# A change to a kernel

A Trainium2 kernel in Tile. Each change is traced through the code before it is run; then its result is given, and at the end why.

## The inputs

From the reference program:

~~~python
D_MODEL = 2048
BATCH = 1
SEQ = 256
DEPTH = 2
HEAD_DIM = 128
MIX_WIDTH = D_MODEL
GDN_HEADS = MIX_WIDTH // (2 * HEAD_DIM)
GDN_WIDTH = GDN_HEADS * HEAD_DIM
LRU_WIDTH = MIX_WIDTH - GDN_WIDTH
LRU_BLOCK = HEAD_DIM
LRU_BLOCKS = LRU_WIDTH // LRU_BLOCK
FOX_HEADS = MIX_WIDTH // (2 * HEAD_DIM)
FOX_WIDTH = FOX_HEADS * HEAD_DIM
MOBA_HEADS = (MIX_WIDTH - FOX_WIDTH) // HEAD_DIM
MOBA_WIDTH = MOBA_HEADS * HEAD_DIM
CONV_WIDTH = 4
GDN_CHUNK = 64
LRU_C = 8.0
FOX_Q_BLOCK = 128
MOBA_BLOCK = 256
MOBA_TOPK = 3
MOBA_Q_CHUNK = 16
ROPE_THETA = 500000.0
ROPE_DIM = HEAD_DIM // 4
D_FF = ((8 * D_MODEL + 3 * 256 - 1) // (3 * 256)) * 256
NORM_EPS = 1e-6
N_EVEN = (DEPTH + 1) // 2
N_ODD = DEPTH // 2
AB_SIZES = (GDN_WIDTH, GDN_WIDTH, GDN_WIDTH, GDN_WIDTH, GDN_HEADS, GDN_HEADS, LRU_WIDTH, LRU_WIDTH)
AB_IN = 4 * GDN_WIDTH + 2 * GDN_HEADS + 2 * LRU_WIDTH
CD_SIZES = (FOX_WIDTH, FOX_WIDTH, FOX_WIDTH, FOX_HEADS, MOBA_WIDTH, MOBA_WIDTH, MOBA_WIDTH)
~~~

The reference program's inputs, by name, type and shape:

~~~text
x: float32 [1, 256, 2048]
ab_norm: float32 [1, 2048]
ab_w_in: float32 [1, 2048, 6160]
ab_conv_qkv: float32 [1, 4, 3072]
ab_a_log: float32 [1, 8]
ab_dt_bias: float32 [1, 8]
ab_out_norm: float32 [1, 128]
ab_lru_conv_w: float32 [1, 4, 1024]
ab_lru_conv_b: float32 [1, 1024]
ab_lru_wa: float32 [1, 8, 128, 128]
ab_lru_ba: float32 [1, 1024]
ab_lru_wx: float32 [1, 8, 128, 128]
ab_lru_bx: float32 [1, 1024]
ab_lru_lambda: float32 [1, 1024]
ab_w_out: float32 [1, 2048, 2048]
cd_norm: float32 [1, 2048]
cd_w_in: float32 [1, 2048, 6152]
cd_f_bias: float32 [1, 8]
cd_w_out: float32 [1, 2048, 2048]
ffn_norm: float32 [2, 2048]
ffn_w_gate: float32 [2, 2048, 5632]
ffn_w_up: float32 [2, 2048, 5632]
ffn_w_down: float32 [2, 5632, 2048]
final_norm: float32 [2048]
~~~

## The kernel

This version passes the check below. Parts that the changes do not touch are left out, as marked.

~~~python
import concourse.bass as bass
from concourse import mybir
from concourse.mybir import dt
F32, F32R, I32 = dt.float32, dt.float32r, dt.int32
AF = mybir.ActivationFunctionType
ALU = mybir.AluOpType
AX = mybir.AxisListType
PSUM = bass.MemoryType.PSUM
D = 2048
T = 256
NK = D // 128
NH = 8
FF = 5632
NJ = FF // 128
NB = FF // 512
EPS = 1e-6
SCALE = 128 ** -0.5
_COLS = [("n0", 16), ("n1", 16), ("n2", 16), ("n3", 16), ("cq", 96), ("cl", 32), ("clb", 8),
         ("lba", 8), ("lbx", 8), ("lam", 8), ("on", 1), ("alog", 8), ("dtb", 8), ("fb", 8)]
COL, _o = {}, 0
for _n, _w in _COLS:
    COL[_n] = (_o, _o + _w)
    _o += _w
NCOL = _o
_TABS = [("ident", 128), ("e16", 16), ("e8", 8), ("ones", 128), ("vm", 128), ("u", 128), ("mz", 128), ("mneg", 128), ("mb", 128),
         ("ml", 32), ("i16", 16), ("half", 2)]
TAB, _o = {}, 0
for _n, _w in _TABS:
    TAB[_n] = (_o, _o + _w)
    _o += _w
NTAB = _o
NTAB0 = 152
HB = 8
class Phase:
    def tile(self, *a, **k):
        return self.pool.tile(*a, **k)
def body(tc, A, out):
    nc = tc.nc
    PE, S, V, G = nc.tensor, nc.scalar, nc.vector, nc.gpsimd
    from contextlib import ExitStack
    es = ExitStack()
    pool = lambda name, bufs, **kw: es.enter_context(tc.tile_pool(name=name, bufs=bufs, **kw))
    cst = pool("cst", 1)
    res = pool("res", 1)
    wr = pool("wr", 3)
    wh = pool("wh", 4)
    wl = pool("wl", 3)
    acc = pool("acc", 4, space=PSUM)
    msp = pool("msp", 4, space=PSUM)
    mx, ogp = Phase(), Phase()
    loads, more = [0], []
    def phase(mixer):
        st = ExitStack()
        sub = lambda name, bufs: st.enter_context(tc.tile_pool(name=name, bufs=bufs))
        ogp.pool = sub("og" if mixer else "hid", 3 if mixer else 1)
        mx.pool = sub("mx" if mixer else "fx", 1)
        more[:] = [] if mixer else [1]
        return st
    def ms(shape, name):
        return msp.tile(shape, F32, tag="ms", name=name)
    h = res.tile([128, 2, D], F32, name="h")
    X = res.tile([128, NK, 2, T], F32R, name="X", tag="X")
    tab = cst.tile([128, NTAB], F32, name="tab")
    col = cst.tile([128, NCOL], F32, name="col")
    nc.sync.dma_start(col[:, 0:16], A["col"][:, 0:16])
    with tc.tile_pool(name="warm", bufs=1) as wp:
        wz = wp.tile([128, 256], F32, name="wz")
        V.memset(wz, 0.0)
        S.activation(wz[:, 0:1], wz[:, 1:2], AF.Copy)
        Pz = ms([128, 256], "Pz")
        for _ in range(11):
            PE.matmul(Pz, wz[:, 128:256], wz[:, 0:256], start=True, stop=True)
    tb = {n: tab[:, a:b] for n, (a, b) in TAB.items()}
    cl = {n: col[:, a:b] for n, (a, b) in COL.items()}
    def rsqrt(y, x, tmp):
        V.tensor_scalar(out=tmp.bitcast(I32), in0=x.bitcast(I32), scalar1=1, scalar2=None, op0=ALU.logical_shift_right)
        V.tensor_scalar(out=y.bitcast(I32), in0=tmp.bitcast(I32), scalar1=-1, scalar2=0x5F3759DF,
                        op0=ALU.mult, op1=ALU.add)
        for _ in range(3):
            V.tensor_tensor(out=tmp, in0=y, in1=y, op=ALU.mult)
            V.scalar_tensor_tensor(out=tmp, in0=tmp, scalar=-0.5, in1=x, op0=ALU.mult, op1=ALU.mult)
            V.scalar_tensor_tensor(out=y, in0=tmp, scalar=1.5, in1=y, op0=ALU.add, op1=ALU.mult)
    def log1p_exp_negabs(y, x, n, name):
        u = mx.tile([128, n], F32, name=name + "_u", tag="sm", bufs=12)
        z = mx.tile([128, n], F32, name=name + "_z", tag="sm", bufs=12)
        z2 = mx.tile([128, n], F32, name=name + "_z2", tag="sm", bufs=12)
        V.scalar_tensor_tensor(out=u, in0=x, scalar=-1.0, in1=x, op0=ALU.mult, op1=ALU.min)
        S.activation(u, u, AF.Exp)
        yield
        V.tensor_scalar_add(z, u, 2.0)
        V.reciprocal(z, z)
        V.tensor_tensor(out=z, in0=z, in1=u, op=ALU.mult)
        V.tensor_tensor(out=z2, in0=z, in1=z, op=ALU.mult)
        V.tensor_scalar(out=y, in0=z2, scalar1=2.0 / 19, scalar2=2.0 / 17, op0=ALU.mult, op1=ALU.add)
        for c in (15, 13, 11, 9, 7, 5, 3, 1):
            V.tensor_tensor(out=y, in0=y, in1=z2, op=ALU.mult)
            V.tensor_scalar_add(y, y, 2.0 / c)
        V.tensor_tensor(out=y, in0=y, in1=z, op=ALU.mult)
    tasks, done = [], set()
    count = [0]
    def start(gen, pace=2):
        if next(gen, tasks) is not tasks:
            tasks.append([count[0], gen, pace])
    def step(t):
        tasks.remove(t)
        if next(t[1], tasks) is not tasks:
            tasks.append([count[0], *t[1:]])
    def run(gen):
        while True:
            try:
                next(gen)
            except StopIteration as e:
                return e.value
    def need(what):
        while what not in done:
            step(tasks[0])
    def finish():
        while tasks:
            step(tasks[0])
    def tick():
        count[0] += 1
        n = 0
        for t in list(tasks):
            if count[0] - t[0] >= t[2] and n < 2:
                step(t)
                n += 1
    def load(src):
        loads[0] += 1
        if more and loads[0] % 4 == 0:
            raw = mx.tile([128, 1024], F32, name="raw4", tag="raw4", bufs=1)
        else:
            raw = wr.tile([128, 1024], F32, name="raw")
        nc.sync.dma_start(raw, src)
        return raw
    def split(raw):
        hi = wh.tile([128, 1024], F32R, name="whi")
        lo = wl.tile([128, 1024], F32R, name="wlo")
        S.copy(hi, raw)
        V.tensor_sub(lo, raw, hi.bitcast(F32))
        return hi, lo
    def unit(src):
        return split(load(src))
    def wstat(src, wide=False, mid=None):
        n = 2 if wide else 1
        P = acc.tile([128, n, T], F32, name="Pw", tag="acc")
        for u in range(2):
            hi, lo = (t.rearrange("p (k n) -> p k n", n=128) for t in unit(src[u]))
            for kk in range(8):
                k = 8 * u + kk
                if wide:
                    PE.matmul(P.rearrange("p a b -> p (a b)"), hi[:, kk], X[:, k].rearrange("p a b -> p (a b)"),
                              start=k == 0, stop=False)
                else:
                    PE.matmul(P[:, 0], hi[:, kk], X[:, k, 0], start=k == 0, stop=False)
                    PE.matmul(P[:, 0], hi[:, kk], X[:, k, 1], start=False, stop=False)
                PE.matmul(P[:, 0], lo[:, kk], X[:, k, 0], start=False, stop=k == NK - 1)
            if u == 1 and mid:
                mid()
            tick()
        return P if wide else P[:, 0]
    def first(srcs, w):
        xt = ogp.tile([128, NK, T], F32, name="xt", tag="og")
        Ps = [ms([128, T], "Pw") for _ in srcs]
        for q in range(4):
            ks, c = slice(4 * q, 4 * q + 4), slice(q % 2 * 512, q % 2 * 512 + 512)
            nc.sync.dma_start(xt[:, ks], A["xt"][:, ks])
            if q % 2 == 0:
                ws = [(wr.tile([128, 1024], F32, name="raw"), wh.tile([128, 1024], F32R, name="whi"),
                       wl.tile([128, 1024], F32R, name="wlo")) for _ in srcs]
            for i, (raw, _, _) in enumerate(ws):
                nc.sync.dma_start(raw[:, c], srcs[i][q // 2][:, c])
            if q == 0:
                nc.sync.dma_start(tab[:, 0:NTAB0], A["tab"][:, 0:NTAB0])
                nc.sync.dma_start(col[:, 16:], A["col"][:, 16:])
            for k in range(4 * q, 4 * q + 4):
                S.activation(X[:, k, 0], xt[:, k], AF.Copy, scale=w[:, k:k + 1])
                V.scalar_tensor_tensor(out=X[:, k, 1], in0=xt[:, k], scalar=w[:, k:k + 1], in1=X[:, k, 0].bitcast(F32),
                                       op0=ALU.mult, op1=ALU.subtract)
            for P, (raw, hi, lo) in zip(Ps, ws):
                S.copy(hi[:, c], raw[:, c])
                V.tensor_sub(lo[:, c], raw[:, c], hi[:, c].bitcast(F32))
                hi, lo = (t.rearrange("p (k n) -> p k n", n=128) for t in (hi, lo))
                for k in range(4 * q, 4 * q + 4):
                    PE.matmul(P, hi[:, k % 8], X[:, k, 0], start=k == 0, stop=False)
                    PE.matmul(P, hi[:, k % 8], X[:, k, 1], start=False, stop=False)
                    PE.matmul(P, lo[:, k % 8], X[:, k, 0], start=False, stop=k == NK - 1)
        return Ps
    def scaled(P, name, scale=1.0, tag="t1", bufs=5):
        a = mx.tile([128, T], F32, name=name, tag=tag, bufs=bufs)
        S.copy(a, P[:, 1])
        V.tensor_tensor(out=a, in0=P[:, 0], in1=a, op=ALU.add)
        if scale == 1.0:
            V.tensor_tensor(out=a, in0=a, in1=nrm["rb"], op=ALU.mult)
        else:
            V.scalar_tensor_tensor(out=a, in0=a, scalar=scale, in1=nrm["rb"], op0=ALU.mult, op1=ALU.mult)
        return a
    def xstat(xk, srcs, tail=0):
        Ps = [acc.tile([128, 512], F32, name=f"Px{t}", tag="acc") for t in range(2)]
        n = len(srcs) * 2
        held = []
        for u, src in enumerate(srcs):
            w = [t.rearrange("p (k n) -> p k n", n=512) for t in unit(src)]
            held.append((u, w))
            if u < len(srcs) - tail:
                todo, held = [(u, w, (0, 1))], []
            elif u < len(srcs) - 1:
                continue
            else:
                todo = [(*x, (t,)) for t in range(2) for x in held]
            for u1, (hi, lo), tt in todo:
                for kk in range(2):
                    k = 2 * u1 + kk
                    x = xk(k)
                    for t in tt:
                        ts = slice(t * 128, (t + 1) * 128)
                        PE.matmul(Ps[t], x[:, 0, ts], hi[:, kk], start=k == 0, stop=False)
                        PE.matmul(Ps[t], x[:, 0, ts], lo[:, kk], start=False, stop=False)
                        PE.matmul(Ps[t], x[:, 1, ts], hi[:, kk], start=False, stop=k == n - 1)
            tick()
        return Ps
    ssp = res.tile([128, 2, 4], F32, name="ssp")
    nrm = {}
    def sumsq(g, *ts):
        for t in ts or range(2):
            j = mx.tile([128, 512], F32, name="junk", tag="t2", bufs=4)
            S.activation(j, h[:, t, g * 512:(g + 1) * 512], AF.Square, accum_out=ssp[:, t, g:g + 1])
    def to_x(g, w, late=False):
        if late:
            yield
        for kt in range(4 * g, 4 * g + 4):
            P = ms([128, T], "Pt")
            for t in range(2):
                PE.transpose(P[:, t * 128:(t + 1) * 128], h[:, t, kt * 128:(kt + 1) * 128], tb["ident"])
            S.activation(X[:, kt, 0], P, AF.Copy, scale=w[:, kt:kt + 1])
            V.scalar_tensor_tensor(out=X[:, kt, 1], in0=P, scalar=w[:, kt:kt + 1], in1=X[:, kt, 0].bitcast(F32),
                                   op0=ALU.mult, op1=ALU.subtract)
    def rstd():
        x = mx.tile([128, 2], F32, name="rx", tag="sm", bufs=12)
        tmp = mx.tile([128, 2], F32, name="rt", tag="sm", bufs=12)
        rs = res.tile([128, 2], F32, name="rs", tag="rs", bufs=2)
        V.tensor_reduce(out=x, in_=ssp, axis=AX.X, op=ALU.add)
        V.tensor_scalar(out=x, in0=x, scalar1=1.0 / D, scalar2=EPS, op0=ALU.mult, op1=ALU.add)
        rsqrt(rs, x, tmp)
        nrm["rs"] = rs
    def rstd_rows():
        rs = nrm["rs"]
        dg = mx.tile([128, 2, 128], F32, name="dg", tag="t1", bufs=5)
        P = ms([128, 2, 128], "Prb")
        for t in range(2):
            V.tensor_scalar_mul(dg[:, t], tb["ident"], rs[:, t:t + 1])
            PE.matmul(P[:, t], tb["ones"], dg[:, t], start=True, stop=True)
        rb = res.tile([128, T], F32, name="rb", tag="rb", bufs=1)
        S.copy(rb, P.rearrange("p a b -> p (a b)"))
        nrm["rb"] = rb
    def out_proj(xk, srcs4, then=None, tail=0):
        for g in range(4):
            Ps = xstat(xk, srcs4(g), tail if g == 3 else 0)
            for t in range(2):
                hs = h[:, t, g * 512:(g + 1) * 512]
                V.tensor_tensor(out=hs, in0=Ps[t], in1=hs, op=ALU.add)
            if then:
                then(g)
    def norm_then(w):
        def f(g):
            sumsq(g)
            start(to_x(g, w, late=True))
            if g == 3:
                finish()
        return f
    def total(a, b, name):
        t = mx.tile([128, 1024], F32, name=name, tag="T", bufs=3)
        V.tensor_tensor(out=t, in0=a, in1=b, op=ALU.add)
        hi = mx.tile([128, 1024], F32R, name="thi", tag="thi", bufs=2)
        lo = mx.tile([128, 1024], F32R, name="tlo", tag="tlo", bufs=2)
        S.copy(hi, t)
        V.tensor_sub(lo, t, hi.bitcast(F32))
        return t, (hi, lo)
    def combine(x4):
        f = mx.tile([128, 4, T], F32, name="cf", tag="cf", bufs=1)
        c = mx.tile([128, 4, 2, 128], F32, name="cc4", tag="cc4", bufs=1)
        r = mx.tile([128, 2, 4, 2, 128], F32R, name="comb", tag="comb", bufs=2)
        V.tensor_tensor(out=f, in0=x4[:, :, 0].bitcast(F32), in1=x4[:, :, 1].bitcast(F32), op=ALU.add)
        a11, a21, a12, a22 = (f[:, 2 * j:2 * j + 2, t * 128:(t + 1) * 128] for j in range(2) for t in range(2))
        for i, (x, y) in enumerate(((a21, a22), (a21, a11), (a22, c[:, 1]), (a12, c[:, 2]))):
            V.tensor_tensor(out=c[:, i], in0=x, in1=y, op=ALU.subtract)
        S.copy(r[:, 0], c)
        V.tensor_tensor(out=r[:, 1], in0=c, in1=r[:, 0].bitcast(F32), op=ALU.subtract)
        return r
    class Bank:
        def __init__(self, t, n):
            self.t, self.n, self.i = t, n, 0
        def add(self, A, B):
            hi, lo = (t.rearrange("p (k n) -> p k n", n=512) for t in B)
            for kk in range(2):
                xh, xl = A(kk)
                PE.matmul(self.t, xh, hi[:, kk], start=self.i == kk == 0, stop=False)
                PE.matmul(self.t, xh, lo[:, kk], start=False, stop=False)
                PE.matmul(self.t, xl, hi[:, kk], start=False, stop=kk == 1 and self.i == self.n - 1)
            self.i += 1
    def block(src, x, comb, nd, hooks, tail=0):
        plain = [(i, u) for m in range(nd) if m not in comb for u in (2 * m, 2 * m + 1) for i in range(2)]
        n, ns = len(plain) // 2, len(comb)
        F = [[Bank(acc.tile([128, 512], F32, name=f"F{t}{i}", tag="acc"), n + (ns if t * i == 0 else 0)) for i in range(2)]
             for t in range(2)]
        M = [Bank(ms([128, 512], f"M{j}"), ns) for j in range(4)]
        def xs(k, t):
            return [x(k)[:, j, t * 128:(t + 1) * 128] for j in range(2)]
        def seven(m):
            c = comb[m]()
            cx = lambda i: lambda kk: [c[:, j, i, kk] for j in range(2)]
            q = lambda j, t: lambda kk: xs(4 * m + 2 * j + kk, t)
            b11 = load(src(0, 2 * m))
            M[0].add(q(0, 0), split(b11))
            yield
            b12 = load(src(1, 2 * m))
            t, w = total(b11, b12, "T1")
            M[1].add(cx(0), w)
            yield
            b22 = load(src(1, 2 * m + 1))
            F[0][1].add(cx(3), split(b22))
            yield
            M[3].add(cx(1), total(b12, b22, "T3")[1])
            yield
            t, w = total(t, b22, "T2")
            M[2].add(cx(2), w)
            yield
            b21 = load(src(0, 2 * m + 1))
            F[0][0].add(q(1, 0), split(b21))
            yield
            F[1][0].add(q(1, 1), total(t, b21, "T4")[1])
            yield
        def ends():
            c1, v, w5, w7 = (mx.tile([128, 512], F32, name=f"e{i}", tag=f"e{i}", bufs=1) for i in range(4))
            S.copy(c1, M[0].t)
            for o, a, b, op in ((v, M[2], c1, ALU.subtract), (w5, M[1], v, ALU.add), (v, M[3], v, ALU.add), (w7, M[3], w5, ALU.add)):
                V.tensor_tensor(out=o, in0=a.t, in1=b, op=op)
            return [[c1, w5], [v, w7]]
        sevens = [s for m in comb for s in [seven(m)] for _ in range(7)]
        lead, trail = 2, 3 if nd > 3 else 2
        gaps = max(len(plain) - lead - trail, 1)
        held, e, k = [], None, 0
        for j, (i, u) in enumerate(plain):
            if j in hooks:
                hooks[j]()
            w = unit(src(i, u))
            held.append((i, u, w))
            if j < len(plain) - tail:
                todo, held = [(*held[0], (0, 1))], []
            elif j < len(plain) - 1:
                continue
            else:
                todo = [(*y, (t,)) for t in range(2) for y in held]
            for i1, u1, w1, tt in todo:
                for t in tt:
                    F[t][i1].add(lambda kk: xs(2 * u1 + kk, t), w1)
            tick()
            while k < len(sevens) and k < (j - lead + 2) * len(sevens) // gaps:
                next(sevens[k])
                k += 1
                if k == len(sevens):
                    e = ends()
        return [[y.t for y in f] for f in F], e
    def ffn(L, then, fin=None):
        gu, dn = A[f"gu{L}"], A[f"dn{L}"]
        todo, cx, ch = [], {}, {}
        def turn():
            hid, j, t, a = todo.pop(0)
            P = ms([128, 4, 128], "Ph")
            for i in range(4):
                PE.transpose(P[:, i], a[:, i * 128:(i + 1) * 128], tb["ident"])
            d = hid[:, 4 * j:4 * j + 4, :, t * 128:(t + 1) * 128]
            S.copy(d[:, :, 0], P)
            V.tensor_tensor(out=d[:, :, 1], in0=P, in1=d[:, :, 0].bitcast(F32), op=ALU.subtract)
        b = 0
        for piece in (4, 4, 3):
            hid = ogp.tile([128, 16, 2, T], F32R, name="hid", tag="hid")
            for j in range(piece):
                hooks = {2: turn, 3: turn} if todo else {}
                if b == 0:
                    hooks[1] = lambda: cx.update({0: combine(X[:, 0:4])})
                    hooks[8] = rstd
                if j == 1:
                    hooks[5] = lambda: ch.update({0: combine(hid[:, 0:4])})
                F, e = block(lambda i, u: gu[b, u, i], lambda k: X[:, k], {0: lambda: cx[0]}, 4, hooks)
                a = [mx.tile([128, 512], F32, name=f"fa{t}", tag="fa", bufs=4) for t in range(2)]
                for t in range(2):
                    r = nrm["rs"][:, t:t + 1]
                    V.tensor_tensor(out=a[t], in0=F[t][0], in1=e[t][0], op=(ALU.add, ALU.subtract)[t])
                    S.activation(a[t], a[t], AF.Silu, scale=r)
                for t in range(2):
                    r = nrm["rs"][:, t:t + 1]
                    V.tensor_tensor(out=e[t][1], in0=F[t][1], in1=e[t][1], op=ALU.add)
                    V.scalar_tensor_tensor(out=a[t], in0=e[t][1], scalar=r, in1=a[t], op0=ALU.mult, op1=ALU.mult)
                    todo.append((hid, j, t, a[t]))
                b += 1
            u0 = 2 * (b - piece)
            for p in range(2):
                end = b == NB and p == 1
                F, e = block(lambda i, u: dn[2 * p + i, u0 + u], lambda k: hid[:, k], {0: lambda: ch[0]}, piece,
                             {2: turn, 3: turn} if todo else {}, 3 if end and fin else 0)
                hs = [[h[:, t, (2 * p + i) * 512:(2 * p + i + 1) * 512] for i in range(2)] for t in range(2)]
                for t in range(2):
                    for i in range(2):
                        V.tensor_tensor(out=e[t][i], in0=hs[t][i], in1=e[t][i], op=ALU.subtract if t > i else ALU.add)
                for t in range(2):
                    for i in range(2):
                        V.tensor_tensor(out=hs[t][i], in0=F[t][i], in1=e[t][i], op=ALU.add)
                    if end and fin:
                        fin(t)
                if b == NB and not (end and fin):
                    then(2 * p)
                    then(2 * p + 1)
    def small_proj(src, n):
        raw = mx.tile([128, NK, n], F32, name="sraw", tag="t1", bufs=5)
        nc.sync.dma_start(raw, src)
        w = mx.tile([128, NK, 2, n], F32R, name="sw2", tag="t2", bufs=4)
        S.copy(w[:, :, 0], raw)
        V.tensor_sub(w[:, :, 1], raw, w[:, :, 0].bitcast(F32))
        P = ms([2 * n, 2 * T], "Ps")
        for k in range(NK):
            PE.matmul(P, w[:, k].rearrange("p a b -> p (a b)"), X[:, k].rearrange("p a b -> p (a b)"),
                      start=k == 0, stop=k == NK - 1)
        sp = mx.tile([2 * n, 2, T], F32, name="sp", tag="t2", bufs=4)
        S.copy(sp.rearrange("p a b -> p (a b)"), P)
        yield
        Q = ms([128, 2, n], "Psq")
        e = tb[f"e{n}"][0:2 * n]
        for t in range(2):
            for i in range(2):
                PE.matmul(Q[:, t], sp[:, i, t * 128:(t + 1) * 128], e, start=i == 0, stop=i == 1)
        o = mx.tile([128, 2, n], F32, name="so", tag="so", bufs=1)
        for t in range(2):
            V.tensor_scalar_mul(o[:, t], Q[:, t], nrm["rs"][:, t:t + 1])
        return o
    def conv(P, w, bias=None):
        x = mx.tile([128, T], F32, name="cx", tag="cx", bufs=1)
        V.tensor_tensor(out=x, in0=P, in1=nrm["rb"], op=ALU.mult)
        c = mx.tile([128, T], F32, name="cv", tag="cv", bufs=4)
        if bias is None:
            S.activation(c, x, AF.Copy, scale=w[:, 3:4])
        else:
            S.activation(c, x, AF.Identity, scale=w[:, 3:4], bias=bias)
        for i in range(1, 4):
            V.scalar_tensor_tensor(out=c[:, i:], in0=x[:, 0:T - i], scalar=w[:, 3 - i:4 - i], in1=c[:, i:],
                                   op0=ALU.mult, op1=ALU.add)
        return c
    def mixer0():
        W = A["w0w"]
        beta = mx.tile([128, 2, NH], F32, name="beta")
        gg = mx.tile([128, 2, NH], F32, name="gg")
        eG = mx.tile([128, 2, 2, NH], F32, name="eG")
        neG = mx.tile([128, NH], F32, name="neG")
        def gates():
            yield
            ba = yield from small_proj(A["w0s"], 16)
            S.activation(beta, ba[:, :, 0:NH], AF.Sigmoid)
            ea = mx.tile([128, NH], F32, name="ea")
            S.activation(ea, cl["alog"], AF.Exp)
            xa = mx.tile([128, 2, NH], F32, name="xa", tag="sm", bufs=12)
            for t in range(2):
                V.tensor_tensor(out=xa[:, t], in0=ba[:, t, NH:], in1=cl["dtb"], op=ALU.add)
            xaf, ggf = (t.rearrange("p a b -> p (a b)") for t in (xa, gg))
            yield from log1p_exp_negabs(ggf, xaf, 16, "sp")
            V.scalar_tensor_tensor(out=ggf, in0=xaf, scalar=0.0, in1=ggf, op0=ALU.max, op1=ALU.add)
            for t in range(2):
                V.scalar_tensor_tensor(out=gg[:, t], in0=gg[:, t], scalar=-1.0, in1=ea, op0=ALU.mult, op1=ALU.mult)
            for _ in range(3):
                yield
            Pc = ms([128, 2, 16], "Pcum")
            PE.matmul(Pc[:, 0], tb["u"], ggf, start=True, stop=True)
            PE.matmul(Pc[:, 1], tb["vm"], ggf, start=True, stop=True)
            S.activation(eG.rearrange("p a b c -> p a (b c)"), Pc, AF.Exp)
            V.tensor_scalar_mul(neG, eG[:, 0, 1], -1.0)
            done.add("gates")
        c8 = mx.tile([128, 8], F32, name="c8")
        def lru_rate():
            nl = mx.tile([128, 16], F32, name="nl", tag="nl", bufs=1)[:, 0:8]
            V.tensor_scalar_mul(nl, cl["lam"], -1.0)
            yield from log1p_exp_negabs(c8, nl, 8, "sl")
            V.scalar_tensor_tensor(out=c8, in0=nl, scalar=0.0, in1=c8, op0=ALU.max, op1=ALU.add)
            V.tensor_scalar_mul(c8, c8, 8.0)
            done.add("rate")
        lsc = []
        HS = mx.tile([128, 8, T], F32, name="HS", tag="hs", bufs=1)
        def lru_tile(n, P, lw):
            R, XI = lsc[0][:, 0], lsc[0][:, 1]
            xc = conv(P, cl["cl"][:, 4 * n:4 * n + 4], cl["clb"][:, n:n + 1])
            yield
            Pg = ms([128, 2, T], "Pgate")
            PE.matmul(Pg[:, 0], lw[:, 0], xc, start=True, stop=True)
            PE.matmul(Pg[:, 1], lw[:, 1], xc, start=True, stop=True)
            S.activation(R[:, n], Pg[:, 0], AF.Sigmoid, bias=cl["lba"][:, n:n + 1])
            S.activation(XI[:, n], Pg[:, 1], AF.Sigmoid, bias=cl["lbx"][:, n:n + 1])
            V.tensor_scalar_mul(R[:, n], R[:, n], c8[:, n:n + 1])
            V.tensor_tensor(out=XI[:, n], in0=XI[:, n], in1=xc, op=ALU.mult)
            done.add(f"lru{n}")
        def lru_scan():
            while not all(f"lru{n}" in done for n in range(8)):
                yield
            yield
            R, XI = lsc[0][:, 0], lsc[0][:, 1]
            halves = [(slice(None), slice(None), slice(a, a + 128)) for a in (0, 128)]
            for b in halves:
                S.activation(HS[b], R[b], AF.Tanh)
                yield
            for b in halves:
                S.activation(R[b], R[b], AF.Exp, scale=-1.0)
                yield
            for n in range(0, 10, 2):
                if n < 8:
                    a2 = mx.tile([128, 2, T], F32, name="a2", tag="t2", bufs=4)
                    S.activation(a2, R[:, n:n + 2], AF.Square)
                if n:
                    V.scalar_tensor_tensor(out=HS[:, n - 2:n], in0=b2, scalar=1.0, in1=HS[:, n - 2:n], op0=ALU.add, op1=ALU.mult)
                b2 = a2
                yield
            for b in halves:
                S.activation(HS[b], HS[b], AF.Sqrt)
                yield
            for n in range(0, 10, 2):
                if n < 8:
                    V.tensor_tensor(out=XI[:, n:n + 2], in0=XI[:, n:n + 2], in1=HS[:, n:n + 2], op=ALU.mult)
                if n:
                    for m in (n - 2, n - 1):
                        V.tensor_tensor_scan(out=HS[:, m], data0=R[:, m], data1=XI[:, m], initial=0.0,
                                             op0=ALU.mult, op1=ALU.add)
                        done.add(f"hs{m}")
                yield
        heads, mats, cols = {}, {}, {}
        def head_conv(hd, i, P, dst):
            c = conv(P, cl["cq"][:, 4 * (8 * i + hd):4 * (8 * i + hd) + 4])
            if dst is None:
                S.activation(c, c, AF.Silu)
                return c
            for ch in range(2):
                S.activation(dst[ch], c[:, ch * 128:(ch + 1) * 128], AF.Silu)
        def head_task(hd, qk, c):
            gr, hh = divmod(hd, 4)
            while "gates" not in done:
                yield
            sq = mx.tile([128, 2, 2, 128], F32, name="sq", tag="t2", bufs=4)
            vg = mx.tile([128, 2, 128], F32, name="vg", tag="t1", bufs=5)
            for ch in range(2):
                S.activation(sq[:, ch], qk[ch], AF.Square)
                V.tensor_scalar_mul(vg[:, ch], tb["vm"], gg[:, ch, hd:hd + 1])
            yield
            Pss = ms([128, 2, 2], "Pss")
            for ch in range(2):
                for which in range(2):
                    PE.matmul(Pss[:, which, ch:ch + 1], sq[:, ch, which], tb["ones"][:, 0:1], start=True, stop=True)
            Pd = ms([128, 2, 128], "Pd")
            for ch in range(2):
                PE.matmul(Pd[:, ch], vg[:, ch], tb["u"], start=True, stop=True)
            dec = mx.tile([128, 2, 128], F32, name="dec", tag="t1", bufs=5)
            S.activation(dec, Pd, AF.Exp)
            V.tensor_tensor(out=dec, in0=dec, in1=tb["u"].unsqueeze(1).to_broadcast([128, 2, 128]), op=ALU.mult)
            x = mx.tile([128, 2, 2], F32, name="ssx", tag="sm", bufs=12)
            tmp = mx.tile([128, 2, 2], F32, name="sst", tag="sm", bufs=12)
            r = mx.tile([128, 2, 2], F32, name="ssr", tag="sm", bufs=12)
            V.tensor_scalar_add(x, Pss, EPS)
            rsqrt(r, x, tmp)
            if hh == 0:
                cols[gr] = mx.tile([128, 4, 2, 4], F32, name="cc", tag="cc", bufs=2)
            cc = cols[gr][:, :, :, hh]
            V.tensor_scalar_mul(cc[:, 0], r[:, 1], SCALE)
            V.tensor_tensor(out=cc[:, 2], in0=x[:, 0], in1=r[:, 0], op=ALU.mult)
            V.tensor_tensor(out=r[:, 1], in0=r[:, 0], in1=r[:, 0], op=ALU.mult)
            V.tensor_tensor(out=cc[:, 1], in0=r[:, 1], in1=beta[:, :, hd], op=ALU.mult)
            V.tensor_tensor(out=cc[:, 3], in0=cc[:, 1], in1=eG[:, 1, :, hd], op=ALU.mult)
            yield
            vt = mx.tile([128, 2, 128], F32, name="vt", tag="vt", bufs=HB)
            kt = mx.tile([128, 128], F32, name="kt", tag="kt", bufs=HB)
            Pv = ms([128, 3, 128], "Pvt")
            for ch in range(2):
                PE.transpose(Pv[:, ch], c[:, ch * 128:(ch + 1) * 128], tb["ident"])
            PE.transpose(Pv[:, 2], qk[0][:, 0], tb["ident"])
            for ch in range(2):
                S.activation(vt[:, ch], Pv[:, ch], AF.Copy, scale=cc[:, 2, ch:ch + 1])
            S.activation(kt, Pv[:, 2], AF.Copy, scale=cc[:, 3, 0:1])
            heads[hd] = (qk[1], vt, kt)
            if hh == 0:
                mats[gr] = ogp.tile([128, 4, 8, 128], F32, name="gsc", tag="og")
                G.memset(mats[gr][:, 3], 0.0)
            CA, Cb = mats[gr][:, 0:2], mats[gr][:, 2]
            Pk = ms([128, 2, 2, 128], "Pkk")
            for ch in range(2):
                PE.matmul(Pk[:, ch].rearrange("p a b -> p (a b)"), qk[ch][:, 0],
# ... lines 588 to 595 left out
        def group_task(gr):
# ... lines 597 to 601 left out
            Xi = mx.tile([128, 8, 32], F32, name="Xi", tag="xi", bufs=1)
            Vc = mx.tile([128, 8, 32], F32, name="Vc", tag="t1", bufs=5)
            L = mx.tile([128, 8, 16], F32, name="L16", tag="l16", bufs=3)
            Xs = mx.tile([128, 8, 16], F32, name="X16", tag="l16", bufs=3)
            tmp = mx.tile([128, 8, 16], F32, name="tmp16", tag="l16", bufs=3)
            def to_px():
                for q in range(4):
                    s = slice(32 * q, 32 * q + 32)
                    V.transpose(out=Px[s, :, s], in_=Xi[s])
# ... lines 611 to 617 left out
            for l in range(1, 15):
# ... lines 619 to 622 left out
                V.tensor_tensor(out=Xs[:, :, 0:n], in0=Xs[:, :, 0:n], in1=tmp[:, :, 0:n], op=ALU.subtract)
                if l % 2 == 0 and l < 14:
                    yield
            for i in range(2):
# ... lines 627 to 635 left out
            V1 = mx.tile([128, 8, 32], F32, name="V1", tag="t1", bufs=5)
# ... lines 637 to 646 left out
            V1 = mx.tile([128, 8, 32], F32, name="V3", tag="t1", bufs=5)
# ... lines 648 to 662 left out
            for ch in range(2):
                z = [heads[hd][1][:, ch] for hd in hds]
                yield
                if ch == 1:
                    zt = mx.tile([128, 4, 128], F32, name="zv", tag="t2", bufs=4)
# ... lines 668 to 678 left out
                y = mx.tile([128, 4, 128], F32, name="y", tag="t2", bufs=4)
# ... lines 680 to 682 left out
                c1 = mx.tile([128, 4, 128], F32, name="c1", tag="t2", bufs=4)
# ... lines 684 to 692 left out
                if ch == 0:
                    PS = ms([128, 4, 128], "PS")
                    for hh, hd in enumerate(hds):
                        PE.matmul(PS[:, hh], heads[hd][2], y[:, hh], start=True, stop=True)
                    Sst = mx.tile([128, 4, 128], F32, name="Sst", tag="Sst", bufs=1)
# ... lines 698 to 701 left out
                o = mx.tile([128, 4, 128], F32, name="orw", tag="orw", bufs=2)
# ... lines 703 to 714 left out
            so = mx.tile([128, 2, 4], F32, name="sso", tag="sm", bufs=12)
            for ch, o in enumerate(outs):
                for hh in range(4):
                    j = mx.tile([128, 128], F32, name="junk2", tag="t2", bufs=4)
                    S.activation(j, o[:, hh], AF.Square, accum_out=so[:, ch, hh:hh + 1])
            yield
            r2 = mx.tile([128, 2, 4], F32, name="rq4b", tag="sm", bufs=12)
            r3 = mx.tile([128, 2, 4], F32, name="rq4c", tag="sm", bufs=12)
# ... lines 723 to 732 left out
            if gr == 0:
                mats["O"] = ogp.tile([128, 8, 2, T], F32R, name="Od", tag="og")
            yield
            for ch, o in enumerate(outs):
                PT = ms([128, 4, 128], "PT")
# ... lines 738 to 741 left out
                V.scalar_tensor_tensor(out=d[:, :, 1], in0=PT, scalar=cl["on"][:, 0:1], in1=d[:, :, 0].bitcast(F32),
                                       op0=ALU.mult, op1=ALU.subtract)
            done.add(f"group{gr}")
        def zproj(zg):
            Ps = xstat(lambda k: X[:, k], [A["w0x"][zg, u] for u in range(8)])
            if zg == 1:
                need("group0")
            zsil = mx.tile([128, 2, 512], F32, name="zsil", tag="zs", bufs=1)
            for t in range(2):
                S.activation(zsil[:, t], Ps[t], AF.Silu, scale=nrm["rs"][:, t:t + 1])
            zs[zg] = zsil
        waiting, qks = [], []
        def convs(n):
            for hd, which, P in [waiting.pop(0) for _ in waiting[:n]]:
                c = head_conv(hd, (1, 0, 2)[which], P, [q[:, which] for q in qks[hd]] if which < 2 else None)
                if which == 2:
                    start(head_task(hd, qks[hd], c))
        def ready():
            rstd_rows()
            start(gates())
        for hd in range(NH):
            qks.append([mx.tile([128, 2, 128], F32, name=f"qk{ch}", tag=f"qk{ch}", bufs=(4, HB)[ch]) for ch in range(2)])
# ... lines 764 to 766 left out
            for which in range(3):
                early = hd == 1 and which < 2
                waiting.append((hd, which, wstat(W[16 + 3 * hd + which], mid=ready if early and which else None)))
                if early and which == 0:
                    for g in range(4):
                        nc.sync.dma_start(h[:, :, g * 512:(g + 1) * 512], A["x"][:, :, g * 512:(g + 1) * 512])
# ... lines 773 to 782 left out
        lsc.append(ogp.tile([128, 2, 8, T], F32, name="lsc", tag="og"))
        for n in range(8):
            lw = mx.tile([128, 2, 128], F32, name="lw", tag="t1", bufs=5)
# ... lines 786 to 790 left out
        Ol = ogp.tile([128, 8, 2, T], F32R, name="Ol", tag="og")
# ... lines 792 to 798 left out
        wo = A["wo0"]
        out_proj(lambda k: Ol[:, k], lambda g: [wo[g, 4 + u] for u in range(4)])
        finish()
        Od = mats["O"]
        out_proj(lambda k: Od[:, k], lambda g: [wo[g, u] for u in range(4)], norm_then(cl["n1"]))
    def mixer1():
        W = A["w1w"]
        lf = mx.tile([128, 2, NH], F32, name="lf")
        nf = mx.tile([8, 2, T], F32R, name="nf", tag="Sst", bufs=1)
        def forget():
            ff = yield from small_proj(A["w1s"], 8)
            xf = mx.tile([128, 2, NH], F32, name="xf", tag="nl", bufs=1)
# ... lines 811 to 824 left out
        rope = mx.tile([32, 2, T], F32, name="rope", tag="zs", bufs=1)
        nc.sync.dma_start(rope, A["rope"])
        vv = ogp.tile([128, 2, 2, 1024], F32, name="vv", tag="og")
        Of = ogp.tile([128, 8, 2, T], F32R, name="Of", tag="og")
        Om = ogp.tile([128, 8, 2, T], F32R, name="Om", tag="og")
        def values(i):
            for g in range(2):
                Ps = xstat(lambda k: X[:, k], [A["w1x"][2 * i + g, u] for u in range(8)])
                if i == g == 0:
                    rstd()
                    start(forget())
                for t in range(2):
                    V.tensor_scalar_mul(vv[:, i, t, g * 512:(g + 1) * 512], Ps[t], nrm["rs"][:, t:t + 1])
        def attend(i, hd, q, k, O):
            if i == 0:
                sel = mx.tile([8, 128], F32R, name="sel", tag="kt", bufs=HB)
# ... lines 841 to 849 left out
            p = mx.tile([128, 3, 128], F32, name="pr", tag="t2", bufs=4)
            m = mx.tile([128, 2], F32, name="mxx", tag="sm", bufs=12)
            s = mx.tile([128, 2], F32, name="sxx", tag="sm", bufs=12)
# ... lines 853 to 864 left out
            PT = ms([128, 3, 128], "PpT")
            for b in range(3):
                PE.transpose(PT[:, b], p[:, b], tb["ident"])
            pt = mx.tile([128, 3, 128], F32, name="pt", tag="t2", bufs=4)
# ... lines 869 to 877 left out
        def qk_head(i, hd):
            r = []
            for which in range(2):
                t = scaled(wstat(W[16 * i + 2 * hd + which], True), "qkt", SCALE if which == 0 else 1.0, "vt", HB)
                if i == 1:
                    sw = mx.tile([32, T], F32, name="sw", tag="t1", bufs=5)
                    V.stream_shuffle(sw, t[0:32], rot)
                    V.tensor_tensor(out=sw, in0=sw, in1=rope[:, 1], op=ALU.mult)
                    V.tensor_tensor(out=t[0:32], in0=t[0:32], in1=rope[:, 0], op=ALU.mult)
                    V.tensor_tensor(out=t[0:32], in0=t[0:32], in1=sw, op=ALU.add)
                r.append(t)
            return r
# ... lines 890 to 897 left out
        wo = A["wo1"]
        out_proj(lambda k: Of[:, k], lambda g: [wo[g, u] for u in range(4)])
        finish()
        out_proj(lambda k: Om[:, k], lambda g: [wo[g, 4 + u] for u in range(4)], norm_then(cl["n3"]))
    with phase(True):
        mixer0()
# ... lines 904 to 909 left out
    def first_half(g):
        if g == 0:
            fo.append(res.tile([128, 3, D], F32, name="fin", tag="X"))
            nc.sync.dma_start(fo[0][:, 2], A["fw"].to_broadcast([128, D]))
        sumsq(g)
        for t in range(2):
            V.tensor_tensor(out=fo[0][:, t, cs[g]], in0=h[:, t, cs[g]], in1=fo[0][:, 2, cs[g]], op=ALU.mult)
        if g == 1:
            V.tensor_reduce(out=part, in_=ssp[:, :, 0:2], axis=AX.X, op=ALU.add)
            V.tensor_scalar(out=part, in0=part, scalar1=1.0 / D, scalar2=EPS, op0=ALU.mult, op1=ALU.add)
            S.activation(pre, part, AF.Sqrt)
# ... lines 921 to 939 left out
    part, pre, xf, yf, zf = (res.tile([128, 2], F32, name=f"fin{i}") for i in range(5))
# ... lines 941 to 943 left out
def layout(inputs):
    import numpy as np
    I = {k: np.asarray(v) for k, v in inputs.items()}
    f = np.float32
    ca = np.ascontiguousarray
    def wtiles(w, cols):
        return ca(np.stack([w[:, c:c + 128].reshape(-1, 128, 128).reshape(2, 8, 128, 128).transpose(0, 2, 1, 3).reshape(2, 128, -1)
                            for c in cols]))
    def xgroups(w, cols):
        return ca(np.stack([w[:, c:c + 512].reshape(-1, 2, 128, 512).transpose(0, 2, 1, 3).reshape(-1, 128, 1024)
                            for c in cols]))
# ... lines 955 to 972 left out
    for L, n in ((0, "ab_w_out"), (1, "cd_w_out")):
        r[f"wo{L}"] = xgroups(I[n][0], [512 * g for g in range(4)])
        gw, uw, dw = I["ffn_w_gate"][L], I["ffn_w_up"][L], I["ffn_w_down"][L]
        r[f"gu{L}"] = ca(np.stack([xgroups(w, [512 * b for b in range(NB)]) for w in (gw, uw)], 2))
        r[f"dn{L}"] = xgroups(dw, [512 * g for g in range(4)])
    r["lruw"] = ca(np.stack([I["ab_lru_wa"][0], I["ab_lru_wx"][0]]).transpose(1, 2, 0, 3))
    r["fw"] = I["final_norm"].reshape(1, D)
    feat = lambda v: v.reshape(-1, 128).T
    rep = lambda v: np.repeat(v.reshape(1, -1), 128, 0)
    taps = lambda w: w.reshape(4, -1, 128).transpose(2, 1, 0).reshape(128, -1)
    parts = dict(n0=feat(I["ab_norm"][0]), n1=feat(I["ffn_norm"][0]), n2=feat(I["cd_norm"][0]), n3=feat(I["ffn_norm"][1]),
                 cq=taps(I["ab_conv_qkv"][0]), cl=taps(I["ab_lru_conv_w"][0]), clb=feat(I["ab_lru_conv_b"][0]),
# ... lines 985 to 1005 left out
def kernel(**inputs):
# ... lines 1007 to 1012 left out
    A = {n: nc.dram_tensor(f"in_{n}", a.shape, dt.from_np(a.dtype), kind="ExternalInput").ap() for n, a in arrays.items()}
    out = nc.dram_tensor("out_h", (128, 2, D), F32, kind="ExternalOutput").ap()
# ... lines 1015 to 1019 left out
~~~

## The check

Each version is built for the chip and then run in the instruction-level simulator with its race detector on. The run must end, and the outputs must be finite and agree with the reference within bounds. A version can fail by a data race, a semaphore race, a deadlock, NaN or inf, wrong values, a read of memory that it has not written, or a refusal by the build. The simulator fills memory that was never written with NaN and refuses most reads of bytes that still belong to an earlier tile. Tile gives a tile its slot at its first write; tiles of one tag take their slots in the order in which the code first writes them, while other ready work may be reordered; a deadlock over slots is found when the kernel is built.

## Change 1, to the kernel above

~~~diff
--- before.py
+++ after.py
@@ -222,7 +222,7 @@
     nrm = {}
     def sumsq(g, *ts):
         for t in ts or range(2):
-            j = mx.tile([128, 512], F32, name="junk", tag="t2", bufs=4)
+            j = mx.tile([128, 512], F32, name="junk", tag="t2", bufs=2 if more else 4)
             S.activation(j, h[:, t, g * 512:(g + 1) * 512], AF.Square, accum_out=ssp[:, t, g:g + 1])
     def to_x(g, w, late=False):
         if late:
@@ -276,9 +276,9 @@
         V.tensor_sub(lo, t, hi.bitcast(F32))
         return t, (hi, lo)
     def combine(x4):
-        f = mx.tile([128, 4, T], F32, name="cf", tag="cf", bufs=1)
-        c = mx.tile([128, 4, 2, 128], F32, name="cc4", tag="cc4", bufs=1)
-        r = mx.tile([128, 2, 4, 2, 128], F32R, name="comb", tag="comb", bufs=2)
+        f = mx.tile([128, 4, T], F32, name="cf", tag="T", bufs=3)
+        c = mx.tile([128, 4, 2, 128], F32, name="cc4", tag="T", bufs=3)
+        r = mx.tile([128, 2, 4, 2, 128], F32R, name="comb", tag="comb", bufs=3)
         V.tensor_tensor(out=f, in0=x4[:, :, 0].bitcast(F32), in1=x4[:, :, 1].bitcast(F32), op=ALU.add)
         a11, a21, a12, a22 = (f[:, 2 * j:2 * j + 2, t * 128:(t + 1) * 128] for j in range(2) for t in range(2))
         for i, (x, y) in enumerate(((a21, a22), (a21, a11), (a22, c[:, 1]), (a12, c[:, 2]))):
@@ -335,8 +335,9 @@
             for o, a, b, op in ((v, M[2], c1, ALU.subtract), (w5, M[1], v, ALU.add), (v, M[3], v, ALU.add), (w7, M[3], w5, ALU.add)):
                 V.tensor_tensor(out=o, in0=a.t, in1=b, op=op)
             return [[c1, w5], [v, w7]]
-        sevens = [s for m in comb for s in [seven(m)] for _ in range(7)]
-        lead, trail = 2, 3 if nd > 3 else 2
+        two = [seven(m) for m in comb]
+        sevens = [two[i] for i in ((0,) * 7 if ns == 1 else (0,) * 7 + (1,) * 7)]
+        lead, trail = 2, 3 if ns == 1 and nd > 3 else 2
         gaps = max(len(plain) - lead - trail, 1)
         held, e, k = [], None, 0
         for j, (i, u) in enumerate(plain):
@@ -381,8 +382,10 @@
                     hooks[8] = rstd
                 if j == 1:
                     hooks[5] = lambda: ch.update({0: combine(hid[:, 0:4])})
-                F, e = block(lambda i, u: gu[b, u, i], lambda k: X[:, k], {0: lambda: cx[0]}, 4, hooks)
-                a = [mx.tile([128, 512], F32, name=f"fa{t}", tag="fa", bufs=4) for t in range(2)]
+                if b == 1:
+                    hooks[0] = lambda: cx.update({1: combine(X[:, 4:8])})
+                F, e = block(lambda i, u: gu[b, u, i], lambda k: X[:, k], {m: lambda m=m: cx[m] for m in range(1 + b % 2)}, 4, hooks)
+                a = [mx.tile([128, 512], F32, name=f"fa{t}", tag="fa", bufs=2) for t in range(2)]
                 for t in range(2):
                     r = nrm["rs"][:, t:t + 1]
                     V.tensor_tensor(out=a[t], in0=F[t][0], in1=e[t][0], op=(ALU.add, ALU.subtract)[t])
~~~

### Trace

1. The diff, hunk by hunk.
 - `sumsq`: `junk`, tag `t2` of the `mx` pool, takes 2 slots when `more` is non-empty, else 4.
 - `combine`: `cf` and `cc4` move to tag `T` (3 slots); `comb` goes from 2 slots to 3.
 - `block`: the list of generator steps is built from `two`; `trail` becomes 2 when `ns` is 2.
 - `ffn`: block 1 gains `hooks[0]`, filling `cx[1]` from `X[:, 4:8]`; odd blocks pass `comb` keys 0 and 1; `fa` goes from 4 slots to 2.

2. `junk`. `phase` sets `more[:] = [] if mixer else [1]` beside a fresh `mx.pool`, so a mixer pool sees 4 and the feed-forward pool sees 2. Printed `t2` users with `bufs=4` (`sw2`, `a2`, `sq`, `pr` among them) are all mixer code. `second_half` is partly left out and is not guessed at. The junk tiles have no reader, so two slots only limit overlap.

3. Space. `comb` is 2·4·2·128·4 = 8192 bytes, so one more slot costs 8 KiB. `cf` and `cc4` free 4 KiB each, `fa` frees 2·2 KiB, and `t2` frees 2·2 KiB. The net is 8 KiB less in the feed-forward pool; a `T` slot is already 4 KiB, which both moved tiles fit.

4. The step list. `seven` has seven `yield`s, so seven `next` calls per generator never meet StopIteration. For an odd block, `plain` covers m = 2, 3: u = 4..7 times i = 0, 1, eight entries. `gaps` = 8−2−2 = 4. The limit `(j - lead + 2) * 14 // 4` is 0, 3, 7, 10, 14 for j = 0..4. Steps 0–2 run at j=1, 3–6 at j=2, 7–9 at j=3, 10–13 at j=4, then `e = ends()`. Even blocks keep 12 entries, `trail` 3, `gaps` 7, as before.

5. Is every combination ready when called? `comb[0]()` runs at j=1 and `cx[0]` dates from block 0. `comb[1]()` runs at step 7, j=3, after `hooks[0]` at j=0. The lambda binds `m=m`. `combine(X[:, 4:8])` matches `xs(4 * m + 2 * j + kk, t)` for m=1, k = 4..7, and weights `src(i, 2..3)`. X is the block input, complete before.

6. Bank counts. n = 8//2 = 4. F00, F01 and F10 get n+2 = 6 adds: four plain and one per `seven`; F11 gets 4. Each M gets one add per `seven`, two in all, with `Bank(..., ns)` at 2. Start falls on the first add of each and stop on the last. Every bank is a full [128, 512] fp32 tile, 2 KiB, so no other group's start clears its bits; the Trainium skill puts the cleared zone at the whole 2 KiB bank by quadrant. `ends()` is linear in M0..M3, so summing two sub-products before it is algebraically right, and the hi/lo products stay.

7. Hooks. Block 1 holds keys 2, 3, 5 and 0; blocks 5 and 9 have 2, 3, 5. All are below 8, so all fire. `hooks[5]` reads `hid[:, 0:4]` after both turns at 2 and 3. `hooks[8] = rstd` belongs to block 0, whose 12 entries reach 8.

8. Tag `T`, 3 slots. In `seven`, T1 lives until T2, and T2 until T4; T3 is short. At each first write at most one older tile has later readers. The `combine` at j=0 runs before any step of its block, the one at j=5 after step 13, so `cf` and `cc4` need two slots with no T tile awaiting later code. In block 0, `combine` at j=1 precedes the first step. Tag `comb`: `cx[0]`, `cx[1]` and one `ch[0]` are live; the next piece's `ch` comes after the previous piece's down blocks have been emitted. Three fit.

9. Tag `fa`, 2 slots. Block b writes `a[0]`, `a[1]` after its own hooks 2 and 3 have consumed the pair of block b−1; the last pair of a piece is consumed in the p=0 down block. Two suffice.

10. Raw tiles. At j=1 the loads are plain, b11, b12, b22; b11 ends at T1. During the plain load of j=2 b12 and b22 are held, so three are live. With `raw4` on every fourth load, b12 as load n has b22 at n+1, plain at n+2, b21 at n+3; it is released by T3 before n+3. b22 is released by T2 before b21. This closes.

11. PSUM tag `ms`, 4 slots. Does the faster schedule collide with `turn`? Odd block: M0 and M1 are first written at j=1. Hook 2 makes `Ph` in a third slot. At j=2, M3 takes the fourth and M2 takes the one that the first `Ph` gives back; its readers `S.copy(d[:, :, 0], P)` and the V subtract precede. At hook 3 the second `Ph` finds M0..M3 all live, since step 7 onward still adds to them and `ends()` reads them at j=4. So in strict code order on PE this would be a cycle.

12. Must the second `Ph` precede the M work? Its transposes cannot get a slot, so they are not ready. What the M release needs: steps 7–13 use X, `cx[1]`, raw, `whi`, `wlo`, T and thi/tlo, and M and F tiles already owning their slots. None reads `hid`, and none first-writes a new `ms` tile, so the same-tag order is untouched. `ends()` writes e0..e3, whose earlier tiles were read by the previous block's adds. Other ready work may be reordered past the waiting transposes.

13. Follow the release. `S.copy(c1, M[0].t)` is M0's last reader; the second `Ph` takes that slot, transposes the old `a[1]`, and writes `hid`. Only then are the j=5 `combine(hid[:, 0:4])` and the new `a[1]` needed, and both lie after `ends()`. No edge runs back from `Ph` to M. The wait resolves, at a cost in time, in blocks 1, 3, 5, 7 and 9 alike.

14. Weighing. Counts, tags, indices and space close. The riskiest new access is the second `Ph` at hook 3, with four M tiles holding all of `msp`; what closes it is that `M[j].add` for m=1 and `ends()` need no new `ms` slot and no `hid`, so they can be scheduled first. If the scheduler did not pass the blocked transposes, the build would report a slot deadlock; that is the chief remaining risk. The extra rounding of a second combined product should be small with hi/lo splits. The forecast is a pass.

Verdict before the run: it passes the check (chance of passing: 69 in 100).

### Result

The version passed the check. It also gave the right result on a Trainium2 chip.

## Why change 1 passed

A near version deadlocked:

~~~text
DeadlockException: Deadlock detected!
Tile fin_19984 (needed by I-19985, InstDMACopy from kernel.py::916) is waiting for a slot of tag 'X' of pool 'res' (bufs=1); all of that tag's slots are held by X_77.
Tile raw_5623 (needed by I-5624, InstDMACopy from kernel.py::133) is waiting for a slot of tag 'raw' (without tag= or offset=, a tile's tag is its name) of pool 'wr' (bufs=3); all of that tag's slots are held by raw_5560, raw_5574, raw_5611.
Tile raw4_5807 (needed by I-5808, InstDMACopy from kernel.py::133) is waiting for a slot of tag 'raw4' (without tag= or offset=, a tile's tag is its name) of pool 'fx' (bufs=1); all of that tag's slots are held by raw4_5668.
[cut]
~~~

From that version to this one:

~~~diff
--- before.py
+++ after.py
@@ -337,5 +337,5 @@
             return [[c1, w5], [v, w7]]
         two = [seven(m) for m in comb]
-        sevens = [two[i] for i in ((0,) * 7 if ns == 1 else (0, 0, 1, 0, 1, 0, 1, 0, 1, 0, 1, 0, 1, 1))]
+        sevens = [two[i] for i in ((0,) * 7 if ns == 1 else (0,) * 7 + (1,) * 7)]
         lead, trail = 2, 3 if ns == 1 and nd > 3 else 2
         gaps = max(len(plain) - lead - trail, 1)
~~~

The riskiest place is the raw slots in an odd block, where two generators share three `raw` slots and one `raw4`. `(0,) * 7 + (1,) * 7` finishes the first generator before the second loads anything. b11 ends at T1, b12 at T3 and b22 at T2, so only b12, b22 and the plain load are live during the plain load of j=2.

The near version ran 0, 0, 1, 0, 1, ... With `gaps` 4 it loads b11 and b12, then the second generator's b11, then at j=2 b22 and the second b12. First b12, second b11 and b22 then stay live, and the second b12 needs a fourth slot. The tile numbers fit: held raw_5560, raw_5574 and raw_5611, waiting raw_5623, with spacings of 14, 37 and 12 that match the tiles and instructions emitted between those loads (the 37 holds the hook's `turn` and the plain load of j=2).

The cycle: T3 would release the first b12, but in tag `T` the second generator's T1 is first written before T3, and that T1 needs the second b12. The deciding rule, that tiles of one tag are first written in code order, is a builder rule stated with the check; the message names the full slots, not the T3 edge. The stalled X and `raw4` follow from it, likely.

The trace in hindsight. The forecast was right. Step 10 decided it: it walked the loads through three raw slots, which is where the near version's build stopped; step 8 covered the `T` slots behind the same cycle. Step 14 ranked the second `Ph` above the raw slots as the chief risk. The result settles the doubt of steps 11 to 14: the second `Ph`, blocked by four live M tiles, gives way to the later M work, and the build ends. It also settles that the second combined product keeps the values within the bounds. No printed line names the `second_half` of step 2, so what that step says of it cannot be checked here.

To carry over. When a change interleaves two generators that hold loaded tiles across yields, count the live tiles of each tag at every load, and check whether the instruction that frees one is queued behind a same-tag first write that needs the waiting load.
